# Hybrid block with SSD, pooling, Fourier mixing and a gated feed-forward

A Trainium2 kernel in Tile, and a series of changes to it. Each change is traced through the code, then its result is given.

The kernel builds a list of stages, one for each slab of weight rows. stream() loads raw slabs some stages ahead through SyncE, splits each into a float32r high and low part, and runs the stage's matmuls on TensorE, mostly into acc tiles in PSUM. Work beside the matmuls (convolutions, the SSD scan, gates, norms, transposes) lives in generators in the list beside: side steps them while credit lasts, and need steps a named one until it has ended. Tiles come from shared tags such as H, Q, acc and aux, and Tile derives the semaphores from what each tile's instructions read and write. The branches are summed into merged, projected and added to the residual to give x1, and last_rows finishes the feed-forward, normalizes the rows and stores io["out"].

## The inputs

The reference program's inputs, by name, type and shape:

~~~text
x: float32 [1, 256, 2048]
c: float32 [1, 2048]
ctx: float32 [1, 256, 2048]
c_ctx: float32 [2048]
w_ada: float32 [1, 2048, 12288]
b_ada: float32 [1, 12288]
norm_mix_w: float32 [1, 2048]
norm_ffn_w: float32 [1, 2048]
w_in: float32 [1, 2048, 13376]
conv_w: float32 [1, 5, 3072]
conv_b: float32 [1, 3072]
a_log: float32 [1, 2, 32]
dt_bias: float32 [1, 2, 32]
d_skip: float32 [1, 32]
ssd_norm_w: float32 [1, 2048]
w_ssd_out: float32 [1, 2048, 2048]
w_pool: float32 [1, 4, 256, 512]
pool_scale: float32 [1, 2048]
w_fourier: float32 [1, 1024, 2048]
w_out: float32 [1, 2048, 2048]
w_ffn_gate: float32 [1, 2048, 5632]
w_ffn_up: float32 [1, 2048, 5632]
w_ffn_down: float32 [1, 5632, 2048]
final_norm_w: float32 [2048]
~~~

## The kernel

This version passes the check below. Parts that the changes do not touch are left out, as marked.

~~~python
from contextlib import ExitStack
import numpy as np
import concourse.bacc as bacc
import concourse.bass as bass
import concourse.tile as tile
from concourse import mybir
from concourse._compat import with_exitstack
from concourse.bass_utils import run_bass_kernel_spmd
F32 = mybir.dt.float32
F32R = mybir.dt.float32r
AF = mybir.ActivationFunctionType
ALU = mybir.AluOpType
P = 128
D = 2048
KT = D // P
SEQ = 256
CTX = 256
EPS = 1e-6
GRID_W = 64
POOL_WINDOWS = (2, 4, 8, 16)
HEADS = 32
HD = 64
XBC = 3072
B_OFF = 2048
C_OFF = 2560
DT_OFF = 3072
Z_OFF = 3136
POOL_OFF = 5184
FOUR_OFF = 6208
GATE_OFF = 7232
N_IN = 13376
D_FF = 5632
CH = 512
NFC = D_FF // CH
PP_C = 0
PP_NM = 32
PP_NF = 48
PP_BSHM = 64
PP_BSCM = 80
PP_BSHF = 96
PP_BSCF = 112
PP_CW = 128
PP_CB = 248
PP_DSK = 272
PP_SN = 288
PP_DTB = 304
PP_AL = 305
PP_N = 306
CC_LE = 0
CC_GT = 128
CC_GE = 256
CC_LT = 384
CC_ONE = 512
CC_ID = 640
CC_SEL = 768
CC_N = 770
CONV_AT = {2: 43, 3: 50}
LEAD, RAWS, PARTS = 2, 5, 3
HS, QS = 28, 17
APART, APART2 = 3, 3
class Stage:
    def __init__(self, src, n, mm, first=None, room=1.45, held=False):
        self.src, self.n, self.mm, self.first, self.room, self.held = src, n, mm, first, room, held
        self.after, self.extra, self.lead = [], [], LEAD
        self.raw = self.parts = None
@with_exitstack
def hybrid_block(ctx: ExitStack, tc, io):
    nc = tc.nc
    x, cx = io["x"], io["ctx"]
    w_ada, w_in = io["w_ada"], io["w_in"]
    V, S, T = nc.vector, nc.scalar, nc.tensor
    def pool(name, bufs, **kw):
        return ctx.enter_context(tc.tile_pool(name=name, bufs=bufs, **kw))
# ... lines 74 to 80 left out
    def nm(s):
        names[0] += 1
        return f"{s}{names[0]}"
    def load(dst, src):
        nc.sync.dma_start(dst, src)
    def H(shape, dt=F32, nme="h"):
        return hp.tile(shape, dt, tag="H", name=nm(nme))
    def Q(shape, dt=F32, nme="q"):
        return qp.tile(shape, dt, tag="Q", name=nm(nme))
    def acc(shape=(P, CH)):
        return psp.tile(list(shape), F32, tag="acc", name=nm("acc"))
    def aux(shape=(P, CH)):
        return psp.tile(list(shape), F32, tag="aux", name=nm("aux"))
    def C(shape, dt=F32, nme="c"):
        n = nm(nme)
        return cst.tile(shape, dt, tag=n, name=n)
    def split(hi, lo, src):
        S.copy(hi, src)
        V.tensor_tensor(lo, src, hi.bitcast(F32), ALU.subtract)
    def rows(w, k0, nk, c0, n):
        return w[k0 * P : (k0 + nk) * P, c0 : c0 + n].rearrange("(k p) n -> p k n", p=P)
    def mm3(out, ah, al, bh, bl, first, last):
        T.matmul(out, ah, bh, start=first, stop=False)
        T.matmul(out, ah, bl, start=False, stop=False)
        T.matmul(out, al, bh, start=False, stop=last)
# ... lines 106 to 109 left out
    def load_upto(k):
        while at["load"] < min(k, len(stages)):
            st = stages[at["load"]]
            at["load"] += 1
            if st.src is not None:
                st.raw = wp.tile([P, 2, st.n], F32, tag="raw", name=nm("raw"), bufs=RAWS)
                load(st.raw, st.src)
            for unit in st.extra:
                unit.raw = wp.tile([P, 2 * CH], F32, tag="raw", name=nm("araw"), bufs=RAWS)
                load(unit.raw, unit.src)
    def split_upto(k):
        while at["split"] < min(k, len(stages)):
            st = stages[at["split"]]
            at["split"] += 1
            if st.src is not None:
                if st.held:
                    hi, lo = H([P, 2, st.n], F32R, nme="hhi"), H([P, 2, st.n], F32R, nme="hlo")
                else:
                    hi = wp.tile([P, 2, st.n], F32R, tag="hi", name=nm("whi"), bufs=PARTS)
                    lo = wp.tile([P, 2, st.n], F32R, tag="lo", name=nm("wlo"), bufs=PARTS)
                split(hi, lo, st.raw)
                st.parts = (hi, lo)
            for unit in st.extra:
                credit[0] -= 1.2
                unit.run()
    def spawn(key, gen, front=False):
        beside.insert(0, (key, gen)) if front else beside.append((key, gen))
    def step(entry):
        try:
            return next(entry[1]) or 0.0
        except StopIteration:
            ended.add(entry[0])
            beside.remove(entry)
            return 0.0
    def need(*keys):
        for key in keys:
            while key not in ended:
                credit[0] -= abs(step(next(e for e in beside if e[0] == key)))
    credit = [0.0]
    def side(room):
        credit[0] = min(credit[0] + room, 3.0)
        for entry in list(beside):
            while credit[0] > 0.2 and entry in beside:
                cost = step(entry)
                credit[0] -= abs(cost)
                if cost >= 0:
                    break
    def stream():
        while at["run"] < len(stages):
            i = at["run"]
            st = stages[i]
            load_upto(i + st.lead + 4)
            split_upto(i + st.lead + 1)
            if st.first:
                st.first()
            again = st.mm(st.parts)
            if again is not None:
                for _ in again:
                    side(st.room)
            if st.room:
                side(st.room)
            for f in st.after:
                f()
            at["run"] += 1
    def add(src, n, mm, **kw):
        stages.append(Stage(src, n, mm, **kw))
        return stages[-1]
    pp = C([P, PP_N], nme="pp")
    cc = C([P, CC_N], nme="cc")
    load(pp, io["pp"])
    LE, GT = cc[:, CC_LE : CC_LE + P], cc[:, CC_GT : CC_GT + P]
    GE, LT = cc[:, CC_GE : CC_GE + P], cc[:, CC_LT : CC_LT + P]
    ONE, ID = cc[:, CC_ONE : CC_ONE + P], cc[:, CC_ID : CC_ID + P]
    SEL = cc[:, CC_SEL : CC_SEL + 2]
# ... lines 184 to 188 left out
    for t in range(4):
        src = (x if t < 2 else cx)[(t % 2) * P : (t % 2 + 1) * P, :]
        halves = [H([P, 1024], nme="xt") for _ in range(2)]
        for i, h in enumerate(halves):
            load(h, src[:, i * 1024 : (i + 1) * 1024])
        tok.append(halves)
        if t == 0:
# ... lines 196 to 247 left out
    def fetch(j, i):
        if j < 8:
            raws[j, i] = H([P, 4, 256], nme="raw")
            load(raws[j, i], rows(w_ada, 4 * (i % 4), 4, i // 4 * D + j * 256, 256))
    def ada_tile(j, i):
        if j >= 8:
            return
        if i == 0:
            aps[j] = aux()
        p = i % 4
        o = slice(i // 4 * 256, (i // 4 + 1) * 256)
        for k in range(4):
            T.matmul(aps[j][32 * k : 32 * k + 32, o], stat[:, 4 * p + k, :], raws[j, i][:, k, :],
                     start=p == 0, stop=p == 3)
        if i == 7:
            aps[j, "sb"] = Q([P, CH], nme="adasb")
            S.copy(aps[j, "sb"], aps[j])
    def ada_sums(j):
        if j >= 8:
            return
        for i in range(4):
            T.matmul(aps[j][:, 2 * i : 2 * i + 2], aps[j, "sb"][:, i * P : (i + 1) * P], SEL, start=True, stop=True)
    def modulate(j):
        if j >= 8:
            return
        k2 = slice(2 * j, 2 * j + 2)
        def col(o):
            return pp[:, o + 2 * j : o + 2 * j + 2].unsqueeze(2).to_broadcast([P, 2, 2])
        r = aps[j][:, 0:8].rearrange("p (a b) -> p a b", b=2)
        V.tensor_tensor(Sm[:, k2, :], r[:, 0:2], col(PP_BSHM), ALU.add)
        V.tensor_tensor(Am[:, k2, :], r[:, 2:4], col(PP_BSCM), ALU.add)
        V.scalar_tensor_tensor(Am[:, k2, :], Am[:, k2, :], 1.0, col(PP_NM), ALU.add, ALU.mult)
        hh[j] = H([P, 2, CH], F32R, nme="hh")
        hl[j] = H([P, 2, CH], F32R, nme="hl")
        for k in range(2):
            kt = 2 * j + k
            for s in range(2):
                v = xnT[j][:, k, s * 256 : (s + 1) * 256]
                V.tensor_scalar(v, v, Am[:, kt, s : s + 1], Sm[:, kt, s : s + 1], ALU.mult, ALU.add)
            S.copy(hh[j][:, k, :], xnT[j][:, k, :])
            yield
        for k in range(2):
            V.tensor_tensor(hl[j][:, k, :], xnT[j][:, k, :], hh[j][:, k, :].bitcast(F32), ALU.subtract)
    for i in range(8):
        fetch(0, i)
# ... lines 293 to 302 left out
    dt_acc = []
    def feature(ps, parts, j, o, first, last):
        hi, lo = parts
        for k in range(2):
# ... lines 307 to 309 left out
        def mm(parts):
            for ct in range(4):
                feature(b_acc[ct], parts, j, ct * P, j == 0, j == 7)
                for i in (2 * ct, 2 * ct + 1):
                    ada_tile(j + 1, i)
                    fetch(j + 2, i)
        return mm
    def stage_x0(j):
        def mm(parts):
            mod = modulate(j + 1)
            for ct in range(4):
                if ct:
                    next(mod, None)
                ps = aux()
                feature(ps, parts, j, ct * P, True, True)
                if j == 0:
                    x_sum[0, ct] = Q([P, 2, 256], nme="xin")
                    S.copy(x_sum[0, ct].rearrange("p a b -> p (a b)"), ps)
                else:
                    v = x_sum[0, ct].rearrange("p a b -> p (a b)")
                    V.tensor_tensor(v, v, ps, ALU.add)
                if ct == 0:
                    ada_sums(j + 1)
            for k in range(2):
                kt = 2 * j + k
                w = dtp[kt // 8][:, kt % 8, :]
                T.matmul(dt_acc[0], w, hh[j][:, k, :], start=kt == 0, stop=False)
                T.matmul(dt_acc[0], w, hl[j][:, k, :], start=False, stop=kt == KT - 1)
# ... lines 338 to 354 left out
    def split_dt():
        for i in range(2):
            split(dtp[i][:, :, 0:64], dtp[i][:, :, 64:128], dtw[:, 8 * i : 8 * i + 8, :])
# ... lines 358 to 368 left out
    SH_F, SC_F, G_M, G_F = 6144, 8192, 4096, 10240
    class Ada:
# ... lines 371 to 375 left out
        def run(self):
            kt = self.kt
            if kt == 0:
                Ada.held[:] = [wp.tile([P, 2 * CH], F32, tag="adacc", name=nm("adacc"), bufs=1)]
            a = Ada.held[0]
            if kt == 0:
                V.tensor_scalar(a, self.raw, sil[:, kt : kt + 1], None, ALU.mult)
            else:
                V.scalar_tensor_tensor(a, self.raw, sil[:, kt : kt + 1], a, ALU.mult, ALU.add)
            if kt == KT - 1:
                parts = []
                for i in range(2):
                    parts.append((Q([P, CH], F32R, nme="ahi"), Q([P, CH], F32R, nme="alo")))
                    split(*parts[i], a[:, i * CH : (i + 1) * CH])
                credit[0] -= 1.3
                spawn(f"ada{self.off}{self.h}", ada_end(self.off, self.h, parts), True)
# ... lines 392 to 428 left out
    def ada_keys(*offs):
        return [f"ada{off}{h}" for off in offs for h in range(2)]
    def units_of(*offs):
        return [(off, h, kt) for off in offs for h in range(2) for kt in range(KT)]
    def plan_ada(units, a, b):
        at_ = [k for k in range(a, b) if stages[k].src is not None]
        for i, u in enumerate(units):
            stages[at_[i * len(at_) // len(units)]].extra.append(Ada(*u))
# ... lines 437 to 451 left out
    def both(a, b):
        live = [a, b]
        while live:
# ... lines 455 to 460 left out
            if cost:
                yield -cost
    def cs(ap):
        return ap[0:64, :]
    ddt = C([P, 4, P], nme="ddt")
# ... lines 466 to 504 left out
        def daf(t):
            return ddt[:, t, 64:96]
        def dab(t):
            return ddt[:, t, 96:128]
# ... lines 509 to 527 left out
    BT = []
    CT = []
# ... lines 530 to 534 left out
    def conv_x(g):
# ... lines 536 to 538 left out
        for i in range(2):
            yield from both(*(conv(xs_of[g][i][:, k], x_sum[g, 2 * i + k], 4 * g + 2 * i + k, 2) for k in range(2)))
    def bh(ap, n):
        return ap.unsqueeze(2).to_broadcast([P, ap.shape[1], n])
    def v8(ap):
        return ap.rearrange("p (h d) -> p h d", d=HD)
    y = [None] * 4
    def ssd(g):
# ... lines 547 to 628 left out
        def operands(b, t):
            h0 = 8 * g + 4 * b
            rhs = []
            W = Q([P, 4, P], nme="W")
            for d, r in enumerate((LE, GE)):
                for a in (dah, dal):
                    rh = Q([P, 4, P], F32R, nme="rh")
                    av = a[:, t, 32 * d + h0 : 32 * d + h0 + 4].bitcast(F32)
                    if a is dah:
                        for i in range(4):
                            S.activation(rh[:, i, :], r, AF.Copy, scale=av[:, i : i + 1])
                    else:
                        V.tensor_tensor(rh, bh(av, P), r.unsqueeze(1).to_broadcast([P, 4, P]), ALU.mult)
                    rhs.append((gt_r if d == 0 else lt_r, rh))
            for i in range(4):
                S.activation(W[:, i, :], cbf[:, t, :], AF.Copy, scale=ddt[:, t, h0 + i : h0 + i + 1])
            return rhs, W
        def head_sums(b, t, rhs, W):
            h0 = 8 * g + 4 * b
            seg = aux([P, 4, P])
            for n, (m, rh) in enumerate(rhs):
                T.matmul(seg, m, rh, start=n == 0, stop=n == 3)
            for i in range(4):
                V.scalar_tensor_tensor(W[:, i, :], cbb[:, t, :], ddt[:, t, 32 + h0 + i : 33 + h0 + i], W[:, i, :],
                                       ALU.mult, ALU.add)
            return seg
        def scaled(seg, W):
            E = Q([P, 4, P], nme="E")
            S.activation(E, seg, AF.Exp)
            V.tensor_tensor(W, W, E, ALU.mult)
        yps = [None, None]
        def products(b, t, W):
            if t == 0:
                yps[b] = aux([P, 2, 256])
            for i in range(4):
                h = 4 * b + i
                T.matmul(yps[b][(h % 2) * 64 : (h % 2) * 64 + 64, i // 2, t * P : (t + 1) * P],
                         xl[:, t, h * HD : (h + 1) * HD], W[:, i, :], start=True, stop=True)
        def skip(b):
            yT = Q([P, 2, 256], nme="yT")
            for i in range(2):
                ct = 4 * g + 2 * b + i
                V.scalar_tensor_tensor(yT[:, i, :], xs[b][:, i, 0, :], pp[:, PP_DSK + ct : PP_DSK + ct + 1],
                                       yps[b][:, i, :], ALU.mult, ALU.add)
            return yT
        def turned_y(yT):
            ps = aux([P, 2, 256])
            for t in range(2):
                for i in range(2):
                    T.transpose(ps[:, t, i * P : (i + 1) * P], yT[:, i, t * P : (t + 1) * P], ID)
            return ps
        def into_y(b, ps):
            yv = y[g][:, :, 256 * b : 256 * b + 256]
            V.tensor_tensor(yv, yv, ps, ALU.add)
        its = [(b, t) for b in range(2) for t in range(2)]
        ops, segs, yTs, turned_ = {}, {}, {}, {}
        for k in range(10):
            cost = 0.0
            if 3 <= k < 7:
                products(*its[k - 3], ops[k - 3][1])
            if 1 <= k < 5:
                segs[k - 1] = head_sums(*its[k - 1], *ops[k - 1])
                cost += 1.1
            if k in (6, 8):
                turned_[k] = turned_y(yTs[k])
            if 2 <= k < 6:
                scaled(segs[k - 2], ops[k - 2][1])
                cost += 0.6
            if k < 4:
                ops[k] = operands(*its[k])
                cost += 1.2
            if k in (5, 7):
                yTs[k + 1] = skip((k - 5) // 2)
                cost += 0.8
            if k in (7, 9):
                into_y((k - 7) // 2, turned_[k - 1])
                cost += 0.7
            yield cost
    lh, ll = [], []
    def h_op(kt, t):
        s = slice(t * P, (t + 1) * P)
        return lh[kt // 4][:, kt % 4, s], ll[kt // 4][:, kt % 4, s]
    def pair_op(ph, pl):
        def op(kt, t):
            s = slice(t * P, (t + 1) * P)
            return ph[kt // 4][:, kt % 4, s], pl[kt // 4][:, kt % 4, s]
        return op
    def mm_pair(ps, op, p, parts, ts, first, last):
        hi, lo = parts
        for t in ts:
            for k in range(2):
                ah, al = op(2 * p + k, t)
                mm3(ps[t], ah, al, hi[:, k, :], lo[:, k, :], first and k == 0, last and k == 1)
    def tokens(w, k0, nk, c0, op, done, first=None):
        ps = []
        n = nk // 2
        for p in range(n):
            def mm(parts, p=p):
                if p == 0:
                    ps.extend((acc(), acc()))
                mm_pair(ps, op, p, parts, range(2), p == 0, p == n - 1)
            st = add(rows(w, k0 + 2 * p, 2, c0, CH), CH, mm, first=first if p == 0 else None)
        st.after.append(lambda: done(ps))
    def phase_c():
        cacc, cin = [], []
        def done():
            CT.append(H([P, 4, 256], nme="CT"))
            def run():
                for i in range(2):
                    c2 = (2 * i, 2 * i + 1)
                    yield from both(*(conv(CT[0][:, ct : ct + 1, :], cin[0][:, ct : ct + 1, :], 20 + ct, 1) for ct in c2))
            spawn("cC", run())
        for b in range(8):
            def mm(parts, b=b):
                hi, lo = parts
                if b == 0:
                    cacc.extend(acc([P, 2, 256]) for _ in range(2))
                for ct in range(4):
                    out = cacc[ct // 2][:, ct % 2]
                    for k in range(2):
                        kt = 2 * b + k
                        c_ = slice(ct * P, (ct + 1) * P)
                        T.matmul(out, hi[:, k, c_], hh[b][:, k, 0:256],
                                 start=kt == 0 and ct % 2 == 0, stop=False, skip_group_check=True)
                        T.matmul(out, hi[:, k, c_], hl[b][:, k, 0:256],
                                 start=False, stop=False, skip_group_check=True)
                        T.matmul(out, lo[:, k, c_], hh[b][:, k, 0:256],
                                 start=False, stop=kt == KT - 1 and ct % 2 == 1, skip_group_check=True)
                    if b == 7 and ct % 2:
                        if ct == 1:
                            cin.append(H([P, 4, 256], nme="cin"))
                        S.copy(cin[0][:, ct - 1 : ct + 1, :], cacc[ct // 2])
            st = add(rows(w_in, 2 * b, 2, C_OFF, CH), CH, mm, room=1.6)
        st.after.append(done)
    def phase_x(g):
        xacc = []
        def done():
            spawn(f"x{g}", conv_x(g))
        for b in range(8):
            def mm(parts, b=b):
                if b == 0:
                    xacc.extend(acc() for _ in range(4))
                for ct in range(4):
                    feature(xacc[ct], parts, b, ct * P, b == 0, b == 7)
                    if b == 7:
                        x_sum[g, ct] = Q([P, 2, 256], nme="xin")
                        S.copy(x_sum[g, ct], xacc[ct].rearrange("p (a b) -> p a b", a=2))
                    if ct == 1:
                        yield
                if g == 3:
                    if b % 2 == 0:
                        lh.append(H([P, 4, 256], F32R, nme="lh"))
                        ll.append(H([P, 4, 256], F32R, nme="ll"))
                    k2 = slice(2 * (b % 2), 2 * (b % 2) + 2)
                    S.copy(lh[-1][:, k2, :], hh[b][:, :, 0:256].bitcast(F32))
                    S.copy(ll[-1][:, k2, :], hl[b][:, :, 0:256].bitcast(F32))
            st = add(rows(w_in, 2 * b, 2, g * CH, CH), CH, mm, room=2.0)
        st.after.append(done)
    zss = C([P, 8], nme="zss")
    def phase_z(g):
        def gated(ps):
            zz = H([P, 2, CH], nme="zz")
            ths = []
            for t in range(2):
                ths.append(Q([P, CH], nme="zt"))
                S.activation(ths[t], ps[t], AF.Tanh, scale=0.5)
            yield 0.0
            for t in range(2):
                V.scalar_tensor_tensor(zz[:, t, :], ths[t], 1.0, ps[t], ALU.add, ALU.mult)
            yield 1.2
            while f"s{g}" not in ended:
                yield 0.0
            for t in range(2):
                V.tensor_tensor(y[g][:, t, :], y[g][:, t, :], zz[:, t, :], ALU.mult)
            yield 1.2
            for t in range(2):
                junk = Q([P, CH], nme="junk")
                S.activation(junk, y[g][:, t, :], AF.Square, accum_out=zss[:, 2 * g + t : 2 * g + t + 1])
            yield 0.0
        tokens(w_in, 0, KT, Z_OFF + g * CH, h_op, lambda ps: spawn(f"z{g}", gated(ps), True))
    dh, dl = [None] * 2, [None] * 2
    ptabs = {}
    def phase_u(c):
        def first():
            ptabs[c] = H([P, 2, 2, 256], nme="t")
            load(ptabs[c], io["ptab"][:, 2 * c : 2 * c + 2])
        def pooled(ps):
            uu = H([P, 2, CH], nme="u")
            for t in range(2):
                S.copy(uu[:, t, :], ps[t])
            dh[c] = H([P, 4, 256], F32R, nme="dh")
            dl[c] = H([P, 4, 256], F32R, nme="dl")
            yield 0.0
            for i in range(2):
                ps = aux([P, 2, 256])
                for k in range(2):
                    for t in range(2):
# ... lines 826 to 834 left out
    def phase_gate(i, n):
        def sig(ps):
            gates[i, n] = []
            for t in range(2):
                g = Q([P, CH], nme="gt")
                S.activation(g, ps[t], AF.Tanh, scale=0.5)
                gates[i, n].append(g)
            yield 0.0
        tokens(w_in, 0, KT, GATE_OFF + i * D + n * CH, h_op, lambda ps: spawn(f"g{i}{n}", sig(ps), True))
    def merge(i, n, scale=None):
        def run(ps):
            need(f"g{i}{n}")
            gt = gates[i, n]
            new = merged[n] is None
            if new:
                merged[n] = H([P, 2, CH], nme="mg")
            for t in range(2):
                m = merged[n][:, t, :]
                o = m if new and scale is None else gt[t]
                V.scalar_tensor_tensor(o, gt[t], 1.0, ps[t], ALU.add, ALU.mult)
                if scale is not None:
                    V.tensor_tensor(m if new else o, o, scale[0], ALU.mult)
                if not new:
                    V.tensor_tensor(m, m, gt[t], ALU.add)
                yield 1.2
        def done(ps):
            spawn(f"m{i}{n}", run(ps), True)
        return done
    def phase_p(n):
        psc = []
        def first():
            need(f"P{n // 2}")
            psc.append(Q([P, CH], nme="psc"))
            load(psc[0], io["pool_scale"][n * CH : (n + 1) * CH].partition_broadcast(P))
        def op(kt, t):
            s = slice(t * P, (t + 1) * P)
            return dh[n // 2][:, 2 * (n % 2) + kt, s], dl[n // 2][:, 2 * (n % 2) + kt, s]
        phase_gate(0, n)
        tokens(io["w_pool"][n], 0, 2, 0, op, merge(0, n, psc), first)
    tabs = []
    fh, fl = [None] * 2, [None] * 2
    def phase_F(c):
        def first():
            if c == 0:
                tabs.extend((H([P, 2, 256], nme="t"), H([P, 2, 2, 256], nme="t")))
                load(tabs[0], io["ftab1"])
                load(tabs[1], io["ftab2"])
        def turned(ps):
# ... lines 883 to 889 left out
            for gi in range(2):
# ... lines 891 to 910 left out
                for o in range(2):
                    sqs.append(Q([P, 256], nme="sq"))
                    S.copy(sqs[o][:, 0:127], pcs[o][:, 129:256])
                    S.copy(f[:, o, 0:129:128], pcs[o][:, 0:129:128])
                yield 0.0
                for o in range(2):
                    V.tensor_tensor(f[:, o, 1:128], pcs[o][:, 1:128], sqs[o][:, 0:127], ALU.subtract)
                    V.tensor_tensor(f[:, o, 255:128:-1], pcs[o][:, 1:128], sqs[o][:, 0:127], ALU.add)
                yield 0.9
                split(fh[c][:, 2 * gi : 2 * gi + 2, :], fl[c][:, 2 * gi : 2 * gi + 2, :], f)
                yield 0.6
        tokens(w_in, 0, KT, FOUR_OFF + c * CH, h_op, lambda ps: spawn(f"F{c}", turned(ps), True), first)
    def phase_f(n):
        phase_gate(1, n)
        tokens(io["w_fourier"], 0, 8, n * CH, pair_op(fh, fl), merge(1, n), lambda: need("F0", "F1"))
    yh, yl = [], []
    def norm_y():
        while not {"ssd", "z0", "z1", "z2", "z3"} <= ended:
            yield 0.0
        S.activation(zss, zss, AF.Sqrt, bias=eps4, scale=1.0 / CH)
        yield 0.0
        V.reciprocal(zss, zss)
        yield 0.2
        for g in range(4):
            for t in range(2):
                V.tensor_scalar(y[g][:, t, :], y[g][:, t, :], zss[:, 2 * g + t : 2 * g + t + 1], None, ALU.mult)
            yh.append(H([P, 4, 256], F32R, nme="yh"))
            yl.append(H([P, 4, 256], F32R, nme="yl"))
            yield 0.8
            pss = []
            for i in range(2):
                ps = aux([P, 2, 256])
                for k in range(2):
                    c = 2 * i + k
                    for t in range(2):
                        T.transpose(ps[:, k, t * P : (t + 1) * P], y[g][:, t, c * P : (c + 1) * P], ID)
                pss.append(ps)
            yield 0.0
            for i in range(2):
                for k in range(2):
                    c = 2 * i + k
                    w = pp[:, PP_SN + 4 * g + c : PP_SN + 4 * g + c + 1]
                    S.activation(yh[g][:, c, :], pss[i][:, k, :], AF.Copy, scale=w)
                    V.scalar_tensor_tensor(yl[g][:, c, :], pss[i][:, k, :], w, yh[g][:, c, :].bitcast(F32),
                                           ALU.mult, ALU.subtract)
                yield 0.8
    def phase_q(n):
        def first():
            need("Y")
        phase_gate(2, n)
        tokens(io["w_ssd_out"], 0, KT, n * CH, pair_op(yh, yl), merge(2, n), first)
    mh, ml = [None] * 4, [None] * 4
    def to_feature(n):
        mh[n], ml[n] = H([P, 4, 256], F32R, nme="fth"), H([P, 4, 256], F32R, nme="ftl")
        pss = []
        for i in range(2):
            ps = aux([P, 2, 256])
            for k in range(2):
                for t in range(2):
                    c = 2 * i + k
                    T.transpose(ps[:, k, t * P : (t + 1) * P], merged[n][:, t, c * P : (c + 1) * P], ID)
            pss.append(ps)
        yield 0.0
        for i in range(2):
            s2 = slice(2 * i, 2 * i + 2)
            S.activation(mh[n][:, s2, :], pss[i], AF.Copy, scale=0.5)
            V.scalar_tensor_tensor(ml[n][:, s2, :], pss[i], 0.5, mh[n][:, s2, :].bitcast(F32), ALU.mult, ALU.subtract)
        yield 1.4
    x1 = [None] * 4
    xss = C([P, 2, 4], nme="xss")
    h2h = [None] * 4
    h2l = [None] * 4
    xrs = {}
    def preload_sqrt(dep):
        j = C([P, 1], nme="pre")
        S.activation(j, dep, AF.Sqrt)
    def rstd(ss, n):
        r = C([P, n], nme="r")
        V.tensor_reduce(r, ss, mybir.AxisListType.X, ALU.add)
        S.activation(r, r, AF.Sqrt, bias=eps, scale=1.0 / D)
        V.reciprocal(r, r)
        return r
    def residual(n, t, ps):
        xo = x1[n]
        V.tensor_tensor(xo[:, t, :], ps, gm[n][:, n % 2, :], ALU.mult)
        V.tensor_tensor(xo[:, t, :], xo[:, t, :], xrs[n][:, t, :], ALU.add)
        junk = Q([P, CH], nme="junk")
        S.activation(junk, xo[:, t, :], AF.Square, accum_out=xss[:, t, n : n + 1])
    def norm_ffn(t):
        if t == 0:
            preload_sqrt(xss[:, 0, 0:1])
        r = rstd(xss[:, t, :], 1)
        dg = Q([P, P], nme="dg")
        V.tensor_scalar(dg, ID, r, None, ALU.mult)
        if t == 0:
            for n in range(4):
                h2h[n], h2l[n] = H([P, 4, 256], F32R, nme="h2h"), H([P, 4, 256], F32R, nme="h2l")
        def turn(n):
            ps = aux([P, 4, P])
            hf = Q([P, 4, P], nme="h2")
            for c in range(4):
                T.matmul(ps[:, c, :], x1[n][:, t, c * P : (c + 1) * P], dg, start=True, stop=True)
            for c in range(4):
                kt = 4 * n + c
                S.activation(hf[:, c, :], ps[:, c, :], AF.Identity, bias=Sf[:, kt : kt + 1], scale=Af[:, kt : kt + 1])
            o = slice(t * P, (t + 1) * P)
            split(h2h[n][:, :, o], h2l[n][:, :, o], hf)
        return turn
# ... lines 1019 to 1024 left out
    def phase_o(n):
        def first():
            need("M0", "M1", "M2")
            ask_x(n)
        def run(ps):
            need(*ada_keys(G_M)[n // 2 : n // 2 + 1])
            for t in range(2):
                residual(n, t, ps[t])
                yield 1.2
# ... lines 1034 to 1043 left out
            def mm(parts):
                if p == 0:
                    ps.extend((acc(), acc()))
                mm_pair(ps, op_m, p, parts, range(2), p == 0, False)
            return mm
        def mm_first(p):
            def mm(parts):
                held.append(parts)
                mm_pair(ps, op_m, p, parts, (0,), False, p == 7)
                if p == 7:
                    need("o0", "o1", "o2", *ada_keys(G_M, SC_F, SH_F))
                    residual(3, 0, ps[0])
                    turns[0] = norm_ffn(0)
# ... lines 1057 to 1067 left out
            def mm(parts):
                if p == 0:
                    pg0.extend((acc(), acc()))
                held2.append(parts)
                mm_pair(pg0, op_h2, p, parts, (0,), p == 0, False)
                if p == APART2 - 1:
                    turns[1](0)
# ... lines 1075 to 1083 left out
            def mm(parts):
                mm_pair(pg0, op_h2, p, parts, range(2), False, p == 7)
# ... lines 1086 to 1100 left out
    def silu(n, ps):
        sg[n] = []
        for t in range(2):
            s = Q([P, CH], nme="sg")
            S.activation(s, ps[t], AF.Tanh, scale=0.5)
            sg[n].append(s)
        yield 0.0
        for t in range(2):
            V.scalar_tensor_tensor(sg[n][t], sg[n][t], 1.0, ps[t], ALU.add, ALU.mult)
            yield 0.6
    def glu(n, ps):
        need(f"a{n}")
        a = sg[n]
        for t in range(2):
            V.tensor_tensor(a[t], a[t], ps[t], ALU.mult)
        yield 1.2
        h, l = H([P, 4, 256], F32R, nme="ah"), H([P, 4, 256], F32R, nme="al")
        pss = []
        for i in range(2):
            ps = aux([P, 2, 256])
            for k in range(2):
                c = 2 * i + k
                for t in range(2):
                    T.transpose(ps[:, k, t * P : (t + 1) * P], a[t][:, c * P : (c + 1) * P], ID)
            pss.append(ps)
        yield 0.0
        for i in range(2):
            s2 = slice(2 * i, 2 * i + 2)
            S.activation(h[:, s2, :], pss[i], AF.Copy, scale=0.5)
            V.scalar_tensor_tensor(l[:, s2, :], pss[i], 0.5, h[:, s2, :].bitcast(F32), ALU.mult, ALU.subtract)
            yield 0.6
        ah[n], al[n] = h, l
    def phase_gate_up(n):
        if n > 0:
            tokens(io["w_ffn_gate"], 0, KT, n * CH, op_h2, lambda ps: spawn(f"a{n}", silu(n, ps), True))
        tokens(io["w_ffn_up"], 0, KT, n * CH, op_h2, lambda ps: spawn(f"b{n}", glu(n, ps), True))
    oss = C([P, 2, 5], nme="oss")
    V.memset(oss, 0.0)
    def add_down(ps, n, t):
        tmp = Q([P, CH], nme="dn")
        V.tensor_tensor(tmp, ps, gf[n][:, n % 2, :], ALU.mult)
        V.tensor_tensor(x1[n][:, t, :], x1[n][:, t, :], tmp, ALU.add)
    def phase_down(n0, n1):
        def op(kt, t):
            s = slice(t * P, (t + 1) * P)
            return ah[n0 + kt // 4][:, kt % 4, s], al[n0 + kt // 4][:, kt % 4, s]
        def done(n):
            def run(ps):
                for t in range(2):
                    add_down(ps[t], n, t)
                    yield 1.2
            return lambda ps: spawn(f"d{n0}{n}", run(ps), True)
        def first():
            need(*(f"b{i}" for i in range(n0, n1)))
            if n0 == 0:
                need(*ada_keys(G_F))
        for n in range(4):
            tokens(io["w_ffn_down"], 4 * n0, 4 * (n1 - n0), n * CH, op, done(n), first if n == 0 else None)
    def last_rows():
        pieces, fw, xo, ps = [], [], [], {}
        def first():
            need("b10")
            for i in range(2):
                f = H([P, 2, CH], nme="t")
                load(f.rearrange("p a b -> p (a b)"), io["final_norm_w"][i * 1024 : (i + 1) * 1024].partition_broadcast(P))
                fw.append(f)
        def block(t, n, i, cs, p):
            if p == 0:
                ps[t] = acc((P, cs.stop - cs.start))
            hi, lo = pieces[2 * n + p]
            op = pair_op(ah[10:11], al[10:11])
            for k in range(2):
                kt = 2 * p + k
                mm3(ps[t], *op(kt, t), hi[:, k, cs], lo[:, k, cs], kt == 0, kt == 3)
            if p == 0:
                return
            v = x1[n][:, t, cs]
            tmp = Q([P, CH], nme="dn")
            V.tensor_tensor(tmp[:, cs], ps[t], gf[n][:, n % 2, cs], ALU.mult)
            V.tensor_tensor(v, v, tmp[:, cs], ALU.add)
            junk = Q([P, CH], nme="junk")
            S.activation(junk[:, cs], v, AF.Square, accum_out=oss[:, t, n + i : n + i + 1])
            if i == 0:
                if t + n == 0:
                    preload_sqrt(oss[:, 0, 0:1])
                if n < 2:
                    if t == 0:
                        xo.append(H([P, 2, CH], nme="xo"))
                    V.tensor_tensor(xo[n][:, t, :], x1[n][:, t, :], fw[n // 2][:, n % 2, :], ALU.mult)
        def finish(t):
            r = rstd(oss[:, t, :], 1)
            for n in range(4):
                v = (xo + x1[2:])[n][:, t, :]
                if n < 2:
                    S.activation(v, v, AF.Copy, scale=r)
                else:
                    V.scalar_tensor_tensor(v, v, r, fw[1][:, n % 2, :], ALU.mult, ALU.mult)
                nc.sync.dma_start(io["out"][t * P : (t + 1) * P, n * CH : (n + 1) * CH], v)
        def spans(n):
            return enumerate((slice(0, CH),) if n < 3 else (slice(0, 256), slice(256, CH)))
        def mm_piece(n, p):
            def mm(parts):
                pieces.append(parts)
                for t in range(2) if n < 2 else (0,):
                    block(t, n, 0, slice(0, CH), p)
                if n < 3 or p == 0:
                    return
                finish(0)
                for m in range(2, 4):
                    for i, cs in spans(m):
                        for q in range(2):
                            block(1, m, i, cs, q)
                finish(1)
            return mm
        for n in range(4):
            for p in range(2):
                add(rows(io["w_ffn_down"], 40 + 2 * p, 2, n * CH, CH), CH, mm_piece(n, p),
                    first=first if n + p == 0 else None, room=0.3 if n else 1.4, held=n > 1)
    def all_ssd():
        for g in range(4):
            while not {f"x{g}", "cB", "cC", "dt"} <= ended:
                yield 0.0
            yield from ssd(g)
            ended.add(f"s{g}")
    def begin():
        def run():
            for key, gen in (("dt", decays()), ("cB", conv_b()), ("x0", conv_x(0))):
                yield from gen
                ended.add(key)
        spawn("begin", run())
        spawn("ssd", all_ssd(), True)
    stages[15].after.append(begin)
    phase_x(1)
    phase_c()
    phase_x(2)
    phase_x(3)
    s_u = len(stages)
    for c in range(2):
        phase_u(c)
        phase_p(2 * c)
        phase_p(2 * c + 1)
    phase_z(0)
    phase_z(1)
    phase_F(0)
    phase_F(1)
    phase_z(2)
    phase_z(3)
    s_f = len(stages)
    for n in range(4):
        phase_f(n)
    s_q = len(stages)
    stages[s_q - 36].after.append(lambda: spawn("Y", norm_y(), True))
    for n in range(4):
        phase_q(n)
        def turn_m(n=n):
            def run():
                while f"m2{n}" not in ended:
                    yield 0.0
                yield 0.0
                yield from to_feature(n)
            spawn(f"M{n}", run(), n == 3)
        stages[-1].after.append(turn_m)
    s_o = len(stages)
    for n in range(4):
        phase_o(n)
    s_g = len(stages)
    done_ = 0
    for a, b in ((0, 4), (4, 8), (8, 10)):
        while done_ < b + 1:
            phase_gate_up(done_)
            done_ += 1
        if a == 0:
            s_d = len(stages)
        phase_down(a, b)
    last_rows()
    u_all = units_of(G_M, SC_F, SH_F)
    plan_ada(u_all[:32], s_u, s_q)
    plan_ada(u_all[32:], s_q, s_o + 10)
    plan_ada(units_of(G_F), s_g + 2, s_d - 4)
    load_upto(6)
    split_upto(1)
    stream()
    for e in list(beside):
        need(e[0])
def _shape_tables():
    k = np.arange(P)
    le = (k[:, None] <= k[None, :]).astype(np.float32)
    ge = (k[:, None] >= k[None, :]).astype(np.float32)
    sel = np.zeros((P, 2), np.float32)
    sel[0::32, 0] = 1
    sel[1::32, 1] = 1
    cc = np.concatenate([le, 1 - le, ge, 1 - ge, np.ones((P, P), np.float32), np.eye(P, dtype=np.float32), sel], 1)
    def box(n, w):
        m = np.zeros((n, n))
        for i in range(n):
            a, b = max(0, i - w // 2), min(n, i + (w - w // 2))
            m[i, a:b] = 1.0 / (b - a)
        return m
    tabs = []
    for w in POOL_WINDOWS:
        m = np.kron(box(SEQ // GRID_W, w), box(GRID_W, w)) - np.eye(SEQ)
        tabs.append(m.T.reshape(2, P, SEQ).transpose(1, 0, 2))
    ptab = np.stack(tabs, 1)
    ang = 2 * np.pi * ((np.arange(256)[:, None] * np.arange(256)[None, :]) % 256) / 256.0
    cos, sin = np.cos(ang) / 16, np.sin(ang) / 16
    f1 = np.concatenate([cos[:, 0:129], sin[:, 1:128]], 1).reshape(2, P, 256).transpose(1, 0, 2)
    f2 = np.stack([cos, sin], 1).reshape(2, P, 2, 256).transpose(1, 0, 2, 3)
    return [np.ascontiguousarray(a, dtype=np.float32) for a in (cc, ptab, f1, f2)]
def kernel(x, c, ctx, c_ctx, w_ada, b_ada, norm_mix_w, norm_ffn_w, w_in, conv_w, conv_b, a_log, dt_bias, d_skip,
           ssd_norm_w, w_ssd_out, w_pool, pool_scale, w_fourier, w_out, w_ffn_gate, w_ffn_up, w_ffn_down,
           final_norm_w):
    def arr(a):
        return np.asarray(a)
    def col(a):
        return arr(a).reshape(-1, P).T
    def col64(a):
        return np.concatenate([arr(a).reshape(64, 1), np.zeros((64, 1), np.float32)], 0)
# ... lines 1318 to 1346 left out
    io = {n: nc.dram_tensor(n, a.shape, F32, kind="ExternalInput").ap() for n, a in arrays.items()}
    io["out"] = nc.dram_tensor("out", (SEQ, D), F32, kind="ExternalOutput").ap()
# ... lines 1349 to 1355 left out
~~~

## The check

Each version is built for the chip and then run in the instruction-level simulator with its race detector on. The run must end, and the outputs must be finite and agree with the reference within bounds. A version can fail by a data race (a PSUM bank conflict among them), a semaphore race, a deadlock, NaN or inf, wrong values, a read of memory that it has not written, or a refusal by the build. The simulator fills memory that was never written with NaN and refuses most reads of bytes that still belong to an earlier tile. Tile gives a tile its slot at its first write; tiles of one tag take their slots in the order in which the code first writes them, while other ready work may be reordered; a deadlock over slots is found when the kernel is built.

## Change 1, to the kernel above

This one passes the check and is taken as given; a later change starts from it.

~~~diff
--- before.py
+++ after.py
@@ -54,6 +54,7 @@
 CC_ID = 640
 CC_SEL = 768
 CC_N = 770
+PROBE = "log"
 CONV_AT = {2: 43, 3: 50}
 LEAD, RAWS, PARTS = 2, 5, 3
 HS, QS = 28, 17
@@ -143,8 +144,13 @@
             return 0.0
     def need(*keys):
         for key in keys:
+            forced = 0
             while key not in ended:
                 credit[0] -= abs(step(next(e for e in beside if e[0] == key)))
+                forced += 1
+            if forced > 1:
+                forcings.append((at["run"], key, forced))
+    forcings = []
     credit = [0.0]
     def side(room):
         credit[0] = min(credit[0] + room, 3.0)
@@ -154,6 +160,8 @@
                 credit[0] -= abs(cost)
                 if cost >= 0:
                     break
+        trail.append((at["run"], round(credit[0], 1), [e[0] for e in beside]))
+    trail = []
     def stream():
         while at["run"] < len(stages):
             i = at["run"]
@@ -171,6 +179,9 @@
             for f in st.after:
                 f()
             at["run"] += 1
+    def probe(name, n, t, ap):
+        if PROBE == name:
+            nc.sync.dma_start(io["out"][t * P : (t + 1) * P, n * CH : (n + 1) * CH], ap)
     def add(src, n, mm, **kw):
         stages.append(Stage(src, n, mm, **kw))
         return stages[-1]
@@ -680,6 +691,9 @@
         def into_y(b, ps):
             yv = y[g][:, :, 256 * b : 256 * b + 256]
             V.tensor_tensor(yv, yv, ps, ALU.add)
+            if b == 1:
+                probe("y", g, 0, y[g][:, 0])
+                probe("y", g, 1, y[g][:, 1])
         its = [(b, t) for b in range(2) for t in range(2)]
         ops, segs, yTs, turned_ = {}, {}, {}, {}
         for k in range(10):
@@ -800,6 +814,7 @@
                 yield 0.0
             for t in range(2):
                 V.tensor_tensor(y[g][:, t, :], y[g][:, t, :], zz[:, t, :], ALU.mult)
+                probe("yz", g, t, y[g][:, t])
             yield 1.2
             for t in range(2):
                 junk = Q([P, CH], nme="junk")
@@ -856,6 +871,7 @@
                     V.tensor_tensor(m if new else o, o, scale[0], ALU.mult)
                 if not new:
                     V.tensor_tensor(m, m, gt[t], ALU.add)
+                probe("m" + "pfq"[i], n, t, m)
                 yield 1.2
         def done(ps):
             spawn(f"m{i}{n}", run(ps), True)
@@ -925,8 +941,6 @@
         tokens(io["w_fourier"], 0, 8, n * CH, pair_op(fh, fl), merge(1, n), lambda: need("F0", "F1"))
     yh, yl = [], []
     def norm_y():
-        while not {"ssd", "z0", "z1", "z2", "z3"} <= ended:
-            yield 0.0
         S.activation(zss, zss, AF.Sqrt, bias=eps4, scale=1.0 / CH)
         yield 0.0
         V.reciprocal(zss, zss)
@@ -962,20 +976,17 @@
     mh, ml = [None] * 4, [None] * 4
     def to_feature(n):
         mh[n], ml[n] = H([P, 4, 256], F32R, nme="fth"), H([P, 4, 256], F32R, nme="ftl")
-        pss = []
         for i in range(2):
             ps = aux([P, 2, 256])
             for k in range(2):
                 for t in range(2):
                     c = 2 * i + k
                     T.transpose(ps[:, k, t * P : (t + 1) * P], merged[n][:, t, c * P : (c + 1) * P], ID)
-            pss.append(ps)
-        yield 0.0
-        for i in range(2):
+            yield 0.0
             s2 = slice(2 * i, 2 * i + 2)
-            S.activation(mh[n][:, s2, :], pss[i], AF.Copy, scale=0.5)
-            V.scalar_tensor_tensor(ml[n][:, s2, :], pss[i], 0.5, mh[n][:, s2, :].bitcast(F32), ALU.mult, ALU.subtract)
-        yield 1.4
+            S.activation(mh[n][:, s2, :], ps, AF.Copy, scale=0.5)
+            V.scalar_tensor_tensor(ml[n][:, s2, :], ps, 0.5, mh[n][:, s2, :].bitcast(F32), ALU.mult, ALU.subtract)
+        yield 1.2
     x1 = [None] * 4
     xss = C([P, 2, 4], nme="xss")
     h2h = [None] * 4
@@ -1248,8 +1259,11 @@
     s_f = len(stages)
     for n in range(4):
         phase_f(n)
+    def start_norm():
+        need("ssd", "z0", "z1", "z2", "z3")
+        spawn("Y", norm_y(), True)
     s_q = len(stages)
-    stages[s_q - 36].after.append(lambda: spawn("Y", norm_y(), True))
+    stages[s_q - 14].after.append(start_norm)
     for n in range(4):
         phase_q(n)
         def turn_m(n=n):
@@ -1274,14 +1288,20 @@
         phase_down(a, b)
     last_rows()
     u_all = units_of(G_M, SC_F, SH_F)
-    plan_ada(u_all[:32], s_u, s_q)
-    plan_ada(u_all[32:], s_q, s_o + 10)
+    plan_ada(u_all[:40], s_u, s_q)
+    plan_ada(u_all[40:], s_q, s_o + 10)
     plan_ada(units_of(G_F), s_g + 2, s_d - 4)
     load_upto(6)
     split_upto(1)
     stream()
     for e in list(beside):
         need(e[0])
+    if PROBE == "log":
+        for f in forcings:
+            print("forced", f)
+        for f in trail:
+            print(*f)
+        print("marks u f q o g d end", s_u, s_f, s_q, s_o, s_g, s_d, len(stages))
 def _shape_tables():
     k = np.arange(P)
     le = (k[:, None] <= k[None, :]).astype(np.float32)
~~~

## Change 2, on top of change 1

~~~diff
--- before.py
+++ after.py
@@ -1007,6 +1007,7 @@
         V.tensor_tensor(xo[:, t, :], xo[:, t, :], xrs[n][:, t, :], ALU.add)
         junk = Q([P, CH], nme="junk")
         S.activation(junk, xo[:, t, :], AF.Square, accum_out=xss[:, t, n : n + 1])
+        probe("x1", n, t, xo[:, t, :])
     def norm_ffn(t):
         if t == 0:
             preload_sqrt(xss[:, 0, 0:1])
@@ -1146,7 +1147,6 @@
             tokens(io["w_ffn_gate"], 0, KT, n * CH, op_h2, lambda ps: spawn(f"a{n}", silu(n, ps), True))
         tokens(io["w_ffn_up"], 0, KT, n * CH, op_h2, lambda ps: spawn(f"b{n}", glu(n, ps), True))
     oss = C([P, 2, 5], nme="oss")
-    V.memset(oss, 0.0)
     def add_down(ps, n, t):
         tmp = Q([P, CH], nme="dn")
         V.tensor_tensor(tmp, ps, gf[n][:, n % 2, :], ALU.mult)
@@ -1206,7 +1206,8 @@
                     S.activation(v, v, AF.Copy, scale=r)
                 else:
                     V.scalar_tensor_tensor(v, v, r, fw[1][:, n % 2, :], ALU.mult, ALU.mult)
-                nc.sync.dma_start(io["out"][t * P : (t + 1) * P, n * CH : (n + 1) * CH], v)
+                if not PROBE:
+                    nc.sync.dma_start(io["out"][t * P : (t + 1) * P, n * CH : (n + 1) * CH], v)
         def spans(n):
             return enumerate((slice(0, CH),) if n < 3 else (slice(0, 256), slice(256, CH)))
         def mm_piece(n, p):
~~~

The change adds a probe of x1 in residual, removes the memset of oss, and puts the final store to io["out"] under `if not PROBE`. Two things are to be checked: whether every column of oss[:, t, :] that rstd reduces is written first for both values of t, and whether finish stores all of io["out"] with PROBE as it is set.

`oss` has the shape `[P, 2, 5]`, and with the memset gone its only writer is block, through `accum_out=oss[:, t, n + i : n + i + 1]`. For t = 0 mm_piece calls `block(t, n, 0, slice(0, CH), p)` with n from 0 to 3 and i always 0, which writes columns 0 to 3. For t = 1 columns 0 and 1 come the same way, m = 2 gives column 2, and `spans(3)` gives columns 3 and 4.

finish(0) calls `rstd(oss[:, t, :], 1)`, and its `V.tensor_reduce` reads five columns. Column 4 of t = 0 has no writer, so the reduction reads bytes never written. Whatever those bytes hold would enter the sum of squares.

PROBE is "log" in the version it starts from. That string is true, so `if not PROBE` drops all eight stores of finish, and no probe name, "x1" included, equals "log". io["out"] therefore has no writer, a second fault. The reduction is met first, because the output is compared only after the run has ended.

Verdict: it reads memory that it has not written, or goes out of bounds.

Result: the version read memory that it had not written, or went out of bounds.

~~~text
RuntimeError: Attempt to read data for sbuf tensor oss103_392 (id: 86) accessed memory that's partially uninitialized
~~~

## Change 3, to the kernel above

~~~diff
--- before.py
+++ after.py
@@ -1201,21 +1201,22 @@
         def mm_piece(n, p):
             def mm(parts):
                 pieces.append(parts)
-                for t in range(2) if n < 2 else (0,):
-                    block(t, n, 0, slice(0, CH), p)
-                if n < 3 or p == 0:
+                if n < 3:
+                    block(0, n, 0, slice(0, CH), p)
                     return
-                finish(0)
-                for m in range(2, 4):
-                    for i, cs in spans(m):
-                        for q in range(2):
-                            block(1, m, i, cs, q)
-                finish(1)
+                if p == 0:
+                    return
+                for t in range(2):
+                    for m in range(4) if t else (3,):
+                        for i, cs in spans(m):
+                            for q in range(2):
+                                block(t, m, i, cs, q)
+                    finish(t)
             return mm
         for n in range(4):
             for p in range(2):
                 add(rows(io["w_ffn_down"], 40 + 2 * p, 2, n * CH, CH), CH, mm_piece(n, p),
-                    first=first if n + p == 0 else None, room=0.3 if n else 1.4, held=n > 1)
+                    first=first if n + p == 0 else None, room=0.3, held=True)
     def all_ssd():
         for g in range(4):
             while not {f"x{g}", "cB", "cC", "dt"} <= ended:
~~~

The change holds all eight last_rows weight pieces in H tiles, runs only row block 0 as the pieces arrive, leaves row block 1 to the last piece, and sets room to 0.3 throughout. Two things are to be checked: whether the H slots suffice for the pieces beside every H tile still live, and whether each add_down into x1 is issued before block squares those rows into oss.

Each piece is split into two `[P, 2, CH]` H tiles, 16 in all, and t = 1 reads every one in the last stage. Beside them last_rows uses fw (2), xo (2), ah[10] and al[10] (2), x1 (4) and gf. Ada works in two halves of 2 * CH columns and gf is read as `gf[n][:, n % 2, :]`, so gf is two blocks. With x1 and gf counted as H tiles the sum is 28, and HS is 28. The four ah and al tiles of 8 and 9 have their last readers in phase_down(8, 10). With lead 2 only two pieces are split by then, so no first write waits for a later reader.

The last add_down calls into x1 come from d80 to d83, each with two steps of 1.2. Every n of phase_down(8, 10) brings four stages of 1.45, so d80 to d82 have ended and credit stands at its cap of 3.0 when d83 is spawned. The side calls after the first two pieces step it: 3.0 to 1.8, then 2.1 to 0.9. x1[3] is first squared in the eighth piece, after both adds.

Verdict: it passes the check.

Result: the version passed the check.

## Change 4, to the kernel above

~~~diff
--- before.py
+++ after.py
@@ -670,40 +670,15 @@
                 ct = 4 * g + 2 * b + i
                 V.scalar_tensor_tensor(yT[:, i, :], xs[b][:, i, 0, :], pp[:, PP_DSK + ct : PP_DSK + ct + 1],
                                        yps[b][:, i, :], ALU.mult, ALU.add)
-            return yT
-        def turned_y(yT):
+            yield 0.8
             ps = aux([P, 2, 256])
             for t in range(2):
                 for i in range(2):
                     T.transpose(ps[:, t, i * P : (i + 1) * P], yT[:, i, t * P : (t + 1) * P], ID)
-            return ps
-        def into_y(b, ps):
+            yield 0.0
             yv = y[g][:, :, 256 * b : 256 * b + 256]
             V.tensor_tensor(yv, yv, ps, ALU.add)
-        its = [(b, t) for b in range(2) for t in range(2)]
-        ops, segs, yTs, turned_ = {}, {}, {}, {}
-        for k in range(10):
-            cost = 0.0
-            if 3 <= k < 7:
-                products(*its[k - 3], ops[k - 3][1])
-            if 1 <= k < 5:
-                segs[k - 1] = head_sums(*its[k - 1], *ops[k - 1])
-                cost += 1.1
-            if k in (6, 8):
-                turned_[k] = turned_y(yTs[k])
-            if 2 <= k < 6:
-                scaled(segs[k - 2], ops[k - 2][1])
-                cost += 0.6
-            if k < 4:
-                ops[k] = operands(*its[k])
-                cost += 1.2
-            if k in (5, 7):
-                yTs[k + 1] = skip((k - 5) // 2)
-                cost += 0.8
-            if k in (7, 9):
-                into_y((k - 7) // 2, turned_[k - 1])
-                cost += 0.7
-            yield cost
+            yield 0.6
     lh, ll = [], []
     def h_op(kt, t):
         s = slice(t * P, (t + 1) * P)
~~~

The change turns skip into a generator that also does the transposes and the addition into y[g], and removes turned_y, into_y and the ten-step loop at the end of ssd. Two things are to be checked: whether operands, head_sums, scaled, products and skip are run for every block of g, and whether y[g] holds its complete sum before "s{g}" enters ended and phase_z reads it.

operands, head_sums, scaled, products and skip are local to ssd. The ten-step loop called the first four for each of the four (b, t) pairs in `its`, and skip for both values of b. After the change ssd ends with the body of skip, whose last line is `yield 0.6`, and no printed line calls any of the five. skip is itself a generator now, so its body would run only if something iterated it, and nothing does. `yps` stays `[None, None]`.

The addition `V.tensor_tensor(yv, yv, ps, ALU.add)` stands only inside skip, so it is never issued. It reads y[g] in the passing kernel, so an earlier line has written that tile, and later reads of it meet no unwritten bytes. all_ssd still runs `yield from ssd(g)` and then `ended.add(f"s{g}")`. gated in phase_z waits for that key alone and then multiplies y[g] by zz.

For all four g, y[g] thus lacks the products of xl with W and the PP_DSK term. Nothing waits for the missing work, so the run ends. norm_y turns these y into yh and yl, phase_q multiplies them by w_ssd_out, and merge adds the result into merged, so the output is computed from incomplete sums.

Verdict: it gives wrong values.

Result: the version gave wrong values.

~~~text
output 0 (1, 256, 2048): relative error 9.118e-01 (under 2e-2 is asked for); farthest at (0, 221, 1154): 2.4961659908294678 for -6.816798686981201
~~~
